# A change to a kernel

A Trainium2 kernel in Tile. Each change is traced through the code before it is run; then its result is given, and at the end why.

## The inputs

From the reference program:

~~~python
D_MODEL = 1024
BATCH = 1
SEQ = 512
DEPTH = 2
CHUNK = 64
N_MEM = 256
D_MIX = D_MODEL
D_A = D_MIX // 2
D_B = D_MIX - D_A
HGRN_KDIM = 128
HGRN_HEADS = D_A // HGRN_KDIM
HGRN_VDIM = D_A // HGRN_HEADS
POOL_WINDOWS = (2, 4, 8, 16)
POOL_GROUPS = len(POOL_WINDOWS)
POOL_CH = D_B // POOL_GROUPS
D_IN = 4 * D_A + D_B
D_FF = ((8 * D_MODEL // 3) + 127) // 128 * 128
XA_HEADS = 4
XA_HEAD_DIM = D_MODEL // XA_HEADS
EPS = 1e-6
kernel_name = 'hymba_hgrn2_pool_macaron_memxattn'
_drawn_inputs = setup_inputs
def setup_inputs(seed: int = 0) -> dict:
    key = jax.random.key(seed)
    ks = jax.random.split(key, 24)
    f32 = jnp.float32
    def nrm(k, shape, scale):
        return jax.random.normal(k, shape, f32) * scale
    def gain(k, shape):
        return 1.0 + 0.1 * jax.random.normal(k, shape, f32)
    L, D, F = DEPTH, D_MODEL, D_FF
    return {
        'x': nrm(ks[0], (BATCH, SEQ, D), 1.0),
        'mem': nrm(ks[1], (BATCH, N_MEM, D), 1.0),
        'ffn1_norm': gain(ks[2], (L, D)),
        'ffn1_w1': nrm(ks[3], (L, D, F), D ** -0.5),
        'ffn1_w3': nrm(ks[4], (L, D, F), D ** -0.5),
        'ffn1_w2': nrm(ks[5], (L, F, D), F ** -0.5),
        'mix_norm': gain(ks[6], (L, D)),
        'w_in': nrm(ks[7], (L, D, D_IN), D ** -0.5),
        'lb_logits': nrm(ks[8], (L, D_A), 1.0),
        'hgrn_norm': gain(ks[9], (L, D_A)),
        'pool_w': nrm(ks[10], (L, POOL_GROUPS, POOL_CH, POOL_CH), POOL_CH ** -0.5),
        'pool_scale': gain(ks[11], (L, D_B)),
        'w_out': nrm(ks[12], (L, D_MIX, D), D_MIX ** -0.5),
        'xa_norm': gain(ks[13], (L, D)),
        'mem_norm': gain(ks[14], (L, D)),
        'xa_wq': nrm(ks[15], (L, D, D), D ** -0.5),
        'xa_wkv': nrm(ks[16], (L, D, 2 * D), D ** -0.5),
        'xa_wo': nrm(ks[17], (L, D, D), D ** -0.5),
        'ffn2_norm': gain(ks[18], (L, D)),
        'ffn2_w1': nrm(ks[19], (L, D, F), D ** -0.5),
        'ffn2_w3': nrm(ks[20], (L, D, F), D ** -0.5),
        'ffn2_w2': nrm(ks[21], (L, F, D), F ** -0.5),
        'final_norm': gain(ks[22], (D,)),
    }
def setup_inputs(seed=0):
    import zlib
    import numpy as np
    out = dict(_drawn_inputs(seed))
    spreads = {}
    factors = {'xa_norm': 4.622, 'mem_norm': 3.164}
    for name, (base, spread) in spreads.items():
        noise = np.random.default_rng([zlib.crc32(name.encode()), seed]).standard_normal(out[name].shape)
        drawn = base * np.exp(spread * noise) if base else spread * noise
        out[name] = __import__('jax').numpy.asarray(drawn.astype(out[name].dtype))
    for name, factor in factors.items():
        out[name] = (out[name] * factor).astype(out[name].dtype)
    return out
~~~

## The kernel

This version passes the check below.

~~~python
from contextlib import ExitStack
import concourse.bass as bass
import concourse.tile as tile
from concourse import mybir
from concourse._compat import with_exitstack
F32 = mybir.dt.float32
F32R = mybir.dt.float32r
I32 = mybir.dt.int32
AF = mybir.ActivationFunctionType
ALU = mybir.AluOpType
AX = mybir.AxisListType
P = 128
D = 1024
T = 512
M = 256
L = 2
NK = D // P
NT = T // P
DA = 512
H = 4
FF = 2816
NJ = FF // P
EPS = 1e-6
XH = 4
XSCALE = 256.0 ** -0.5
SLOTS = 38
PLAIN = 6
PARTS = ((0, 8), (8, 16), (16, 22))
VECS = {"ffn1_norm": 8, "mix_norm": 8, "xa_norm": 8, "mem_norm": 8, "ffn2_norm": 8,
        "hgrn_norm": 4, "pool_scale": 4, "lb_logits": 4}
MASKS = (1, 2, 4, 8, 16, 32)
VROW = {}
NV = 0
for _name, _n in VECS.items():
    VROW[_name] = NV
    NV += L * _n
@with_exitstack
def trunk_kernel(ctx: ExitStack, tc: tile.TileContext, ap: dict, out: bass.AP):
    nc = tc.nc
    pe, act, dve, pool = nc.tensor, nc.scalar, nc.vector, nc.gpsimd
    const = ctx.enter_context(tc.tile_pool(name="const", bufs=1))
    sp = ctx.enter_context(tc.tile_pool(name="sp", bufs=SLOTS))
    tp = ctx.enter_context(tc.tile_pool(name="tp", bufs=2))
    sm = ctx.enter_context(tc.tile_pool(name="sm", bufs=3))
    pacc = ctx.enter_context(tc.tile_pool(name="pacc", bufs=4, space=bass.MemoryType.PSUM))
    pp = ctx.enter_context(tc.tile_pool(name="pp", bufs=4, space=bass.MemoryType.PSUM))
    def acc_tile():
        return pacc.tile([P, 512], F32, tag="acc", name="acc")
    def ps_tile():
        return pp.tile([P, 512], F32, tag="ps", name="ps")
    def h_pair():
        t = s_tile([P, 2, 512], F32R, "h")
        return t[:, 0], t[:, 1]
    def s_tile(shape, dt, name):
        return sp.tile(shape, dt, tag="s", name=name)
    def split(hi, lo, src, scale=None):
        if scale is None:
            act.copy(hi, src)
            dve.tensor_tensor(lo, src, hi.bitcast(F32), op=ALU.subtract)
        else:
            act.activation(hi, src, AF.Copy, scale=scale)
            dve.scalar_tensor_tensor(lo, src, scale, hi.bitcast(F32), op0=ALU.mult, op1=ALU.subtract)
    def mm3(o, a, b, start, stop, more=False):
        pe.matmul(o, a[0], b[0], start=start, stop=False, skip_group_check=more)
        pe.matmul(o, a[0], b[1], start=False, stop=False, skip_group_check=more)
        pe.matmul(o, a[1], b[0], start=False, stop=stop, skip_group_check=more)
    class Weights:
        SPLIT, LOAD = 3, 7
        def __init__(self):
            self.src, self.raw, self.hl, self.at, self.todo = [], {}, {}, 0, []
        def cols(self, w, c):
            self.src.append((w[c], NK, P))
        def block(self, w, c):
            self.src.append((w[c], w[c + 1]))
        def rows(self, w, k, n, lo, hi):
            self.src.append((w.rearrange("(k p) d -> p k d", p=P)[:, k:k + n, lo:hi], n, hi - lo))
        def project(self, w, nk, order=None):
            for half in range(2):
                for g in groups(nk, order):
                    self.rows(w, g[0], len(g), half * 512, (half + 1) * 512)
        def ahead(self, i, n):
            m = 0
            while i < len(self.src) and m < n:
                yield i
                m += 2 if len(self.src[i]) == 2 else 1
                i += 1
        def load(self, i):
            if i in self.raw or i in self.hl:
                return
            if len(self.src[i]) == 2:
                ts = []
                for src in self.src[i]:
                    t = s_tile([P, 1024], F32, "raw")
                    nc.sync.dma_start(t.rearrange("p (a b) -> p a b", b=P), src)
                    ts.append(t)
                self.raw[i] = ts
                return
            src, a, b = self.src[i]
            t = s_tile([P, 1024], F32, "raw")
            tv = t[:, :a * b].rearrange("p (a b) -> p a b", b=b)
            for c in range(0, a, a if i else a // 2):
                ce = c + (a if i else a // 2)
                nc.sync.dma_start(tv[:, c:ce], src[:, c:ce])
            self.raw[i] = t
        def cut(self, i):
            if i in self.hl:
                return
            self.load(i)
            raw = self.raw.pop(i)
            if len(self.src[i]) == 2:
                r1, r2 = raw
                halves = lambda t: (t[:, :512], t[:, 512:])
                a11, a12 = halves(r1)
                a21, a22 = halves(r2)
                pair = lambda: (s_tile([P, 1024], F32R, "whi"), s_tile([P, 1024], F32R, "wlo"))
                h0, l0 = pair()
                split(h0, l0, r1)
                yield
                s1 = s_tile([P, 1024], F32, "wsum")
                dve.tensor_tensor(s1[:, :512], a11, a21, op=ALU.add)
                dve.tensor_tensor(s1[:, 512:], a21, a22, op=ALU.add)
                yield
                h1, l1 = pair()
                split(h1, l1, s1)
                yield
                s2 = s_tile([P, 1024], F32, "wsum")
                dve.tensor_tensor(s2[:, :512], s1[:, 512:], a11, op=ALU.add)
                dve.tensor_tensor(s2[:, 512:], s2[:, :512], a12, op=ALU.add)
                yield
                h2, l2 = pair()
                split(h2, l2, s2)
                yield
                t = s_tile([P, 2, 512], F32R, "w22")
                split(t[:, 0], t[:, 1], a22)
                parts = [*zip(halves(h0) + halves(h1) + halves(h2), halves(l0) + halves(l1) + halves(l2)), (t[:, 0], t[:, 1])]
                self.hl[i] = dict(zip(("a11", "a12", "c1", "s1", "q", "f", "a22"),
                                      [tuple(x.rearrange("p (a b) -> p a b", b=P) for x in p) for p in parts]))
                yield
                return
            _, a, b = self.src[i]
            hi, lo = s_tile([P, 1024], F32R, "whi"), s_tile([P, 1024], F32R, "wlo")
            n = a * b
            step = n if i else n // 2
            for c in range(0, n, step):
                split(hi[:, c:c + step], lo[:, c:c + step], raw[:, c:c + step])
            self.hl[i] = tuple(t[:, :n].rearrange("p (a b) -> p a b", b=b) for t in (hi, lo))
            yield
        def step(self):
            while self.todo:
                if next(self.todo[0], self) is self:
                    self.todo.pop(0)
                else:
                    return
        def first(self):
            self.todo.append(self.cut(0))
            self.step()
        def next(self):
            i = self.at
            self.at += 1
            while self.todo:
                self.step()
            ahead = [*self.ahead(i, self.SPLIT)]
            if i + self.SPLIT == len(self.src) - 1:
                ahead.append(i + self.SPLIT)
            block = len(self.src[i]) == 2
            for j in ahead:
                if j not in self.hl:
                    self.todo.append(self.cut(j))
                    if not block or j == i:
                        while self.todo:
                            self.step()
            for j in self.ahead(i, self.LOAD):
                self.load(j)
            return self.hl.pop(i)
    def groups(nk, order=None):
        order = list(order or range(nk))
        return [order[i:i + 2] for i in range(0, nk, 2)]
    wts = Weights()
    MIX_OUT = [6, 7, 4, 5, 0, 1, 2, 3]
    POOL_ORDER = [3, 2, 1, 0]
    for l in range(L):
        for w1, w3, w2 in (("ffn1_w1", "ffn1_w3", "ffn1_w2"), ("ffn2_w1", "ffn2_w3", "ffn2_w2")):
            for lo, hi in PARTS:
                for j in range(lo, hi):
                    if j < PLAIN:
                        wts.cols(ap[w1][l], j)
                        wts.cols(ap[w3][l], j)
                    elif j % 2 == 0:
                        wts.block(ap[w1][l], j)
                        wts.block(ap[w3][l], j)
                if hi == NJ and w1 == "ffn2_w1" and l == L - 1:
                    for k in [*range(lo, hi)] * 2:
                        wts.rows(ap[w2][l], k, 1, 0, D)
                else:
                    wts.project(ap[w2][l][lo * P:hi * P, :], hi - lo)
            if w1 == "ffn1_w1":
                for c in (4, 5, 6, 7, 0, 1, 2, 3, 12, 13, 14, 15):
                    wts.cols(ap["w_in"][l], c)
                for k in range(0, NK, 2):
                    wts.rows(ap["w_in_v"][l], k, 2, 0, DA)
                for g in POOL_ORDER:
                    wts.cols(ap["w_in"][l], 16 + g)
                wts.project(ap["w_out"][l], NK, MIX_OUT)
                for c in range(NK):
                    wts.cols(ap["xa_wk"][l], c)
                for c in range(NK):
                    wts.cols(ap["xa_wq"][l], c)
                for k in range(NK):
                    wts.rows(ap["xa_wv"][l], k, 1, 0, D)
                wts.project(ap["xa_wo"][l], NK)
    xall = const.tile([P, NK, T], F32, name="xall")
    xT = [xall[:, d] for d in range(NK)]
    vec = const.tile([P, NV], F32, name="vec")
    nc.scalar.dma_start(vec, ap["vec"])
    wts.load(0)
    for c, ce in ((0, 1), (1, 2), (2, 4), (4, 6), (6, 8)):
        nc.sync.dma_start(xall[:, c:ce], ap["x"][:, c:ce])
        if c == 2:
            wts.load(1)
    fixed = const.tile([P, P + 16 + 64 * len(MASKS)], F32, name="fixed")
    nc.sync.dma_start(fixed, ap["fixed"])
    ident = fixed[:, :P]
    cnt = fixed[:, P:P + 16]
    masks = {}
    for i, m in enumerate(MASKS):
        masks[m] = fixed[:, P + 16 + 64 * i:P + 16 + 64 * (i + 1)].bitcast(I32)
    ones = const.tile([P, P], F32, name="ones")
    pool.memset(ones, 1.0)
    ones_r = const.tile([P, P], F32R, name="ones_r")
    act.copy(ones_r, ones)
    nhalf = const.tile([P, 4], F32, name="nhalf")
    pool.memset(nhalf, -0.5)
    def vcol(name, l, i):
        c = VROW[name] + VECS[name] * l + i
        return vec[:, c:c + 1]
    lbt = const.tile([P, L, H], F32, name="lbt")
    olb = const.tile([P, L, H], F32, name="olb")
    def lower_bounds():
        at = VROW["lb_logits"]
        lg = [vec[:, at + l * H:at + (l + 1) * H] for l in range(L)]
        lmx = sm.tile([P, H], F32, tag="lmx", name="lmx", bufs=1)
        le = sm.tile([P, L, H], F32, tag="le", name="le", bufs=1)
        lsum = sm.tile([P, H], F32, tag="lsum", name="lsum", bufs=1)
        dve.tensor_tensor(lmx, lg[0], lg[1], op=ALU.max)
        for l in range(L):
            dve.tensor_tensor(le[:, l], lg[l], lmx, op=ALU.subtract)
        act.activation(le, le, AF.Exp)
        dve.tensor_tensor(lsum, le[:, 0], le[:, 1], op=ALU.add)
        dve.reciprocal(lsum, lsum)
        for l in range(L):
            dve.tensor_tensor(le[:, l], le[:, l], lsum, op=ALU.mult)
        dve.tensor_tensor(lbt[:, 0], le[:, 0], le[:, 0], op=ALU.subtract)
        dve.tensor_tensor(lsum, le[:, 0], le[:, 1], op=ALU.add)
        dve.tensor_tensor(lbt[:, 1], lsum, le[:, 0], op=ALU.subtract)
        dve.tensor_scalar(olb, lbt, -1.0, 1.0, op0=ALU.mult, op1=ALU.add)
    memr = const.tile([P, M], F32, name="memr")
    def prepare_mem():
        mr = [s_tile([P, D], F32, "mraw") for _ in range(2)]
        for i in range(2):
            nc.sync.dma_start(mr[i], ap["mem"][i * P:(i + 1) * P, :])
        yield
        mss = sm.tile([P, 2], F32, tag="mss", name="mss", bufs=1)
        for i in range(2):
            junk = s_tile([P, D], F32, "mjunk")
            act.activation(junk, mr[i], AF.Square, accum_out=mss[:, i:i + 1])
        mrs = sm.tile([P, 2], F32, tag="mrs", name="mrs", bufs=1)
        dve.tensor_scalar(mss, mss, 1.0 / D, EPS, op0=ALU.mult, op1=ALU.add)
        pool.tensor_tensor(mrs, mss, nhalf[:, :2], op=ALU.pow)
        dg = diagonals(mrs, 2)
        yield
        pr = col_to_row(dg, 2)
        act.copy(memr, pr[:, :M])
    def col_rsqrt(sq, inv, tag, tile=acc_tile):
        ps = tile()
        for i in range(NT):
            pe.matmul(ps[:, i:i + 1], sq[:, i * P:(i + 1) * P], ones[:, 0:1], start=True, stop=True)
        v = sm.tile([P, NT], F32, tag="v", name="v")
        dve.tensor_scalar(v, ps[:, :NT], inv, EPS, op0=ALU.mult, op1=ALU.add)
        col = sm.tile([P, NT], F32, tag=tag, name=tag)
        pool.tensor_tensor(col, v, nhalf, op=ALU.pow)
        return col
    def diagonals(col, n=NT):
        dg = s_tile([P, 2, NT, P], F32R, "dg")
        hi = sm.tile([P, NT], F32R, tag="chi", name="chi")[:, :n]
        lo = sm.tile([P, NT], F32, tag="clo", name="clo")[:, :n]
        dve.tensor_copy(hi, col)
        dve.tensor_tensor(lo, col, hi.bitcast(F32), op=ALU.subtract)
        for i in range(n):
            dve.tensor_scalar(dg[:, 0, i], ident, hi[:, i:i + 1].bitcast(F32), None, op0=ALU.mult)
            dve.tensor_scalar(dg[:, 1, i], ident, lo[:, i:i + 1], None, op0=ALU.mult)
        return dg
    def col_to_row(dg, n=NT, tile=acc_tile):
        pr = tile()
        for c in range(2):
            pe.matmul(pr[:, :n * P], ones_r, dg[:, c, :n].rearrange("p a b -> p (a b)"), start=c == 0, stop=c == 1)
        return pr
    class Norm:
        def __init__(self, gain, l, row=True, late=2):
            self.gain, self.l, self.row, self.late = gain, l, row, late
            self.h = [None] * NK
            self.sq = None
            self.ticks = 0
            self.waiting = []
            self.r = self.col = None
        def add(self, d):
            self.part(d)
            self.square(d)
        def part(self, d):
            hi, lo = h_pair()
            split(hi, lo, xT[d], scale=vcol(self.gain, self.l, d))
            self.h[d] = (hi, lo)
        def square(self, d):
            s = tp.tile([P, T], F32, tag="sq", name="sq")
            act.activation(s, xT[d], AF.Square)
            if self.sq is None:
                self.sq = s
            else:
                a = tp.tile([P, T], F32, tag="sqa", name="sqa")
                pool.tensor_tensor(a, self.sq, s, op=ALU.add)
                self.sq = a
        def tick(self):
            self.ticks += 1
            if self.ticks == self.late:
                self.col = col_rsqrt(self.sq, 1.0 / D, "rcol")
                if self.row:
                    self.dg = diagonals(self.col)
            if self.ticks == self.late + 1 and self.row:
                pr = col_to_row(self.dg)
                self.r = tp.tile([P, T], F32, tag="rrow", name="rrow", bufs=1)
                act.copy(self.r, pr)
                for fn in self.waiting:
                    fn()
        def then(self, fn):
            if self.r is None:
                self.waiting.append(fn)
            else:
                fn()
    def project(nk, parts, f, after, order=None, tiles=(ps_tile, acc_tile), between=()):
        gs = groups(nk, order)
        between = list(between)
        late = []
        for half in range(2):
            accs = [tiles[half]() for _ in range(4)]
            for gi, g in enumerate(gs):
                whl = wts.next()
                n = len(g)
                last = gi == len(gs) - 1
                todo = [(c, e) for e in range(n) for c in range(4)]
                if last:
                    todo = [(c, e) for c in range(4) for e in range(n)]
                for c, e in todo:
                    a = (whl[0][:, e, c * P:(c + 1) * P], whl[1][:, e, c * P:(c + 1) * P])
                    mm3(accs[c], a, parts[g[e]], start=gi == 0 and e == 0, stop=last and e == n - 1)
                    if last and e == n - 1:
                        d = half * 4 + c
                        dve.scalar_tensor_tensor(xT[d], accs[c], f, xT[d], op0=ALU.mult, op1=ALU.add)
                        if half:
                            after(d)
                        else:
                            late.append(d)
                if between:
                    between.pop(0)()
                if half:
                    for d in late[:2]:
                        after(d)
                    late = late[2:]
    def col_matmul(ps, parts, n=T):
        whl = wts.next()
        for k in range(NK):
            mm3(ps[:, :n], (whl[0][:, k, :], whl[1][:, k, :]), parts[k], start=k == 0, stop=k == NK - 1)
    HT = T // 2
    class Pairs:
        def __init__(self, norm):
            self.norm = norm
            self.b = {f: tuple(s_tile([P, 4, HT], F32R, f"b{e}") for e in "hl")
                      for f in ("b11", "b21", "b22", "t1", "t2", "t3", "t4")}
            self.open = None
        def operands(self):
            n = self.norm
            top, low = ([s_tile([P, 2, T], F32, x) for _ in range(2)] for x in ("top", "low"))
            def scaled(ts, d0):
                for e in range(4):
                    dve.scalar_tensor_tensor(ts[e // 2][:, e % 2], xT[d0 + e], vcol(n.gain, n.l, d0 + e), n.r,
                                             op0=ALU.mult, op1=ALU.mult)
            def part(ts, half):
                return [t[:, :, half * HT:(half + 1) * HT] for t in ts]
            def cut(f, ts):
                hi, lo = self.b[f]
                if len(ts) == 1:
                    split(hi, lo, ts[0])
                else:
                    for i, t in enumerate(ts):
                        split(hi[:, 2 * i:2 * i + 2], lo[:, 2 * i:2 * i + 2], t)
            def sums(fn, a, b):
                t = s_tile([P, 4, HT], F32, "bsum")
                for i in range(2):
                    fn(t[:, 2 * i:2 * i + 2], a[i], b[i])
                return t
            def less(o, a, b):
                dve.tensor_tensor(o, a, b, op=ALU.subtract)
            def both(o, a, b):
                dve.scalar_tensor_tensor(o, a, -1.0, b, op0=ALU.mult, op1=ALU.subtract)
            two = lambda t: [t[:, 0:2], t[:, 2:4]]
            scaled(top, 0)
            b11, b12 = part(top, 0), part(top, 1)
            cut("b11", b11)
            t1 = sums(less, b11, b12)
            cut("t1", [t1])
            yield
            scaled(low, 4)
            b21, b22 = part(low, 0), part(low, 1)
            cut("b21", b21)
            t2 = sums(both, two(t1), b22)
            cut("t2", [t2])
            yield
            cut("b22", b22)
            cut("t3", [sums(less, b22, b12)])
            yield
            cut("t4", [sums(both, two(t2), b21)])
        def product(self, ps, a, b, start):
            a, b = self.w[a], self.b[b]
            for k in range(4):
                mm3(ps[:, :HT], (a[0][:, k], a[1][:, k]), (b[0][:, k], b[1][:, k]), start=start and k == 0, stop=k == 3,
                    more=not start)
        def keep(self, ps):
            t = tp.tile([P, HT], F32, tag="keep", name="keep", bufs=6)
            act.copy(t, ps[:, :HT])
            return t
        def block(self, out):
            w = wts.next()
            last, self.open = self.open, None
            self.w = w
            z, y, x = ps_tile(), acc_tile(), acc_tile()
            self.product(z, "a11", "b11", True)
            c1 = self.keep(z)
            wts.step()
            if last:
                last[0]()
            self.w = w
            self.product(y, "s1", "t1", True)
            p5 = self.keep(y)
            wts.step()
            self.product(x, "a12", "b21", True)
            out.add(0, 0, x, c1)
            wts.step()
            if last:
                last[1]()
            self.w = w
            self.product(z, "q", "t2", False)
            u = self.keep(z)
            wts.step()
            self.product(y, "f", "b22", False)
            out.add(0, 1, y, u)
            wts.step()
            def third():
                self.w = w
                self.product(z, "c1", "t3", False)
                out.add(1, 1, z, p5)
            def fourth():
                self.w = w
                self.product(z, "a22", "t4", False)
                out.done(z)
            self.open = third, fourth
        def close(self):
            for fn in self.open or ():
                fn()
            self.open = None
    class Gate:
        def __init__(self):
            self.t = [tp.tile([P, T], F32, tag="gate", name="gate", bufs=4) for _ in range(2)]
        def add(self, i, half, ps, t):
            o = self.t[i][:, half * HT:(half + 1) * HT]
            dve.tensor_tensor(o, ps[:, :HT], t, op=ALU.add)
            if half:
                o = self.t[0] if i == 0 else o
                act.activation(o, o, AF.Silu, scale=-1.0 if i else 1.0)
        def done(self, ps):
            act.activation(self.t[1][:, :HT], ps[:, :HT], AF.Silu, scale=-1.0)
    class Up:
        def __init__(self, gate, a):
            self.gate = gate
            self.a = a
            self.t = [tp.tile([P, T], F32, tag="up", name="up", bufs=3) for _ in range(2)]
        def add(self, i, half, ps, t):
            o = self.t[i][:, half * HT:(half + 1) * HT]
            dve.tensor_tensor(o, ps[:, :HT], t, op=ALU.add)
            if i:
                dve.scalar_tensor_tensor(o, o, -1.0, self.gate.t[1][:, HT:], op0=ALU.mult, op1=ALU.mult)
            elif half:
                dve.tensor_tensor(self.t[0], self.t[0], self.gate.t[0], op=ALU.mult)
                split(self.a[0][0], self.a[0][1], self.t[0])
        def done(self, ps):
            dve.scalar_tensor_tensor(self.t[1][:, :HT], ps[:, :HT], -1.0, self.gate.t[1][:, :HT], op0=ALU.mult, op1=ALU.mult)
            split(self.a[1][0], self.a[1][1], self.t[1])
    def ffn(norm, after, start=None, between=None):
        pairs = None
        for lo, hi in PARTS:
            a = []
            for j in range(lo, hi):
                if j >= PLAIN:
                    ahl = s_tile([P, 2, T], F32R, "ahl")
                    a.append((ahl[:, 0], ahl[:, 1]))
                    if j % 2:
                        gate = Gate()
                        pairs.block(gate)
                        pairs.block(Up(gate, a[-2:]))
                        if between:
                            next(between, None)
                    continue
                if start and j < 2:
                    if j == 0:
                        first = start(norm)
                    p1, p3 = first[2 * j:2 * j + 2]
                else:
                    p1, p3 = ps_tile(), None
                    col_matmul(p1, norm.h)
                norm.tick()
                t1 = tp.tile([P, T], F32, tag="gate", name="t1", bufs=4)
                def left(p1=p1, t1=t1):
                    dve.tensor_tensor(t1, p1, norm.r, op=ALU.mult)
                    act.activation(t1, t1, AF.Silu)
                norm.then(left)
                if p3 is None:
                    p3 = ps_tile()
                    col_matmul(p3, norm.h)
                norm.tick()
                t3 = tp.tile([P, T], F32, tag="up", name="t3", bufs=3)
                ahl = s_tile([P, 2, T], F32R, "ahl")
                def right(p3=p3, t1=t1, t3=t3, ahl=ahl):
                    dve.tensor_tensor(t3, p3, norm.r, op=ALU.mult)
                    pool.tensor_tensor(t3, t1, t3, op=ALU.mult)
                    split(ahl[:, 0], ahl[:, 1], t3)
                norm.then(right)
                a.append((ahl[:, 0], ahl[:, 1]))
                if between:
                    next(between, None)
                if j == 1:
                    pairs = Pairs(norm)
                    operands = pairs.operands()
                if j:
                    next(operands, None)
            for _ in operands:
                pass
            pairs.close()
            if hi == NJ and after is None:
                return a
            project(hi - lo, a, 0.5, after if hi == NJ else (lambda d: None), tiles=(acc_tile, ps_tile))
    def mix(l, norm, after):
        f = [s_tile([P, 2, T], F32, "f") for _ in range(2)]
        kg = [s_tile([P, 2, T], F32, "kg") for _ in range(2)]
        q = [s_tile([P, 2, T], F32, "q") for _ in range(2)]
        qf = [s_tile([P, 2, T], F32, "qf") for _ in range(2)]
        atd = [s_tile([P, 2, NT, P], F32, "atd") for _ in range(2)]
        pw = s_tile([P, 4, P], F32, "pw")
        nc.sync.dma_start(pw, ap["pool_w"][l])
        for h in range(H):
            ps = ps_tile()
            col_matmul(ps, norm.h)
            norm.tick()
            def forget(h=h, ps=ps):
                z = tp.tile([P, T], F32, tag="gate", name="z", bufs=4)
                sn = tp.tile([P, T], F32, tag="up", name="sn", bufs=3)
                dve.tensor_tensor(z, ps, norm.r, op=ALU.mult)
                act.activation(sn, z, AF.Sigmoid, scale=-1.0)
                act.activation(z, z, AF.Sigmoid)
                dve.tensor_scalar(f[h // 2][:, h % 2], z, olb[:, l, h:h + 1], lbt[:, l, h:h + 1], op0=ALU.mult, op1=ALU.add)
                dve.tensor_scalar(kg[h // 2][:, h % 2], sn, olb[:, l, h:h + 1], None, op0=ALU.mult)
            norm.then(forget)
        r = norm.r
        for h in range(H):
            ps = ps_tile()
            col_matmul(ps, norm.h)
            dve.tensor_tensor(q[h // 2][:, h % 2], ps, r, op=ALU.mult)
            pool.tensor_tensor(qf[h // 2][:, h % 2], q[h // 2][:, h % 2], f[h // 2][:, h % 2], op=ALU.mult)
        off = [None] * H
        def products(a, b):
            t = tp.tile([P, T], F32, tag="sq", name="qk")
            hl = s_tile([P, 2, T], F32R, "qkp")
            pool.tensor_tensor(t if len(a.shape) == 2 else t.rearrange("p (h n) -> p h n", h=2), a, b, op=ALU.mult)
            split(hl[:, 0], hl[:, 1], t)
            return hl
        def column_sums(ps, hl):
            for c in range(2):
                pe.matmul(ps, ones_r, hl[:, c], start=c == 0, stop=c == 1)
        def place(g, m, ps):
            for hh in range(2):
                o = atd[g][:, hh].rearrange("p i (b e j) -> p i b e j", e=2, j=m)
                src = ps[:, hh * 256:(hh + 1) * 256].rearrange("p (i b j) -> p i b j", i=NT, j=m)
                mk = masks[m].rearrange("p (b j) -> p b j", j=m)
                for i in range(NT):
                    dve.copy_predicated(o[:, i, :, 1, :], mk, src[:, i])
        def levels():
            tot = f
            odd = [qf[g].rearrange("p h (n e) -> p h n e", e=2)[:, :, :, 1] for g in range(2)]
            even = [kg[g].rearrange("p h (n e) -> p h n e", e=2)[:, :, :, 0] for g in range(2)]
            near = [[products(q[g][:, hh], kg[g][:, hh]) for hh in range(2)] + [products(odd[g], even[g])] for g in range(2)]
            yield
            for m in (1, 2, 4, 8, 16, 32, 64, 128, 256):
                nb = T // (2 * m)
                tots = [None, None]
                for g in range(2):
                    if m == 1:
                        for hh in range(2):
                            ps = ps_tile()
                            column_sums(ps, near[g][hh])
                            dve.tensor_tensor(atd[g][:, hh], ps.rearrange("p (i t) -> p i t", t=P),
                                              ident.rearrange("p (o t) -> p o t", o=1).broadcast_to([P, NT, P]), op=ALU.mult)
                            yield
                        ps = ps_tile()
                        column_sums(ps, near[g][2])
                        place(g, m, ps)
                    elif m <= 32:
                        ps = ps_tile()
                        for hh in range(2):
                            for i in range(NT):
                                sl = slice(i * P, (i + 1) * P)
                                rhs = qf[g][:, hh, sl].rearrange("p (b e j) -> p b e j", e=2, j=m)[:, :, 1, :]
                                o = ps[:, (hh * NT + i) * 64:(hh * NT + i + 1) * 64]
                                pe.matmul(o, kg[g][:, hh, sl], rhs, start=True, stop=True)
                        place(g, m, ps)
                    elif m == 64:
                        ps = ps_tile()
                        for hh in range(2):
                            for i in range(NT):
                                a = kg[g][:, hh, i * P:i * P + 64]
                                b = qf[g][:, hh, i * P + 64:(i + 1) * P]
                                pe.matmul(ps[0:64, (hh * NT + i) * 64:(hh * NT + i + 1) * 64], a, b, start=True, stop=True)
                        dve.tensor_copy(atd[g][0:64, :, :, 64:128].rearrange("p h i t -> p (h i) t"),
                                        ps[0:64, :].rearrange("p (x t) -> p x t", t=64))
                    elif m == 128:
                        ps = ps_tile()
                        for hh in range(2):
                            off[2 * g + hh] = s_tile([P, 768], F32, "off")
                            for e in range(2):
                                a = kg[g][:, hh, 2 * e * P:(2 * e + 1) * P]
                                b = qf[g][:, hh, (2 * e + 1) * P:(2 * e + 2) * P]
                                pe.matmul(ps[:, (hh * 2 + e) * P:(hh * 2 + e + 1) * P], a, b, start=True, stop=True)
                        for hh in range(2):
                            act.copy(off[2 * g + hh][:, 0:128], ps[:, hh * 256:hh * 256 + 128])
                            act.copy(off[2 * g + hh][:, 640:768], ps[:, hh * 256 + 128:hh * 256 + 256])
                    else:
                        for hh in range(2):
                            ps = ps_tile()
                            for e in range(2):
                                pe.matmul(ps[:, e * 256:(e + 1) * 256], kg[g][:, hh, e * P:(e + 1) * P],
                                          qf[g][:, hh, 256:512], start=True, stop=True)
                            act.copy(off[2 * g + hh][:, 128:640], ps)
                    if m < 256:
                        tv = tot[g].rearrange("p h (b e) -> p h b e", e=2)
                        kv = kg[g].rearrange("p h (b e j) -> p h b e j", e=2, j=m)
                        qv = qf[g].rearrange("p h (b e j) -> p h b e j", e=2, j=m)
                        for hh in range(2):
                            dve.tensor_tensor(kv[:, hh, :, 0, :], kv[:, hh, :, 0, :],
                                              tv[:, hh, :, 1:2].broadcast_to([P, nb, m]), op=ALU.mult)
                            dve.tensor_tensor(qv[:, hh, :, 1, :], qv[:, hh, :, 1, :],
                                              tv[:, hh, :, 0:1].broadcast_to([P, nb, m]), op=ALU.mult)
                        nt_ = s_tile([P, 2, nb], F32, "tot") if m == 1 else sm.tile([P, 2, nb], F32, tag=f"tot{m}", name="tot", bufs=2)
                        dve.tensor_tensor(nt_, tv[:, :, :, 0], tv[:, :, :, 1], op=ALU.mult)
                        tots[g] = nt_
                    yield
                tot = tots
        lev = levels()
        def step(n=1):
            for _ in range(n):
                next(lev, None)
        step()
        sg = [s_tile([P, 2, T], F32, "sg") for _ in range(2)]
        for h in range(H):
            ps = ps_tile()
            col_matmul(ps, norm.h)
            t1 = tp.tile([P, T], F32, tag="gate", name="gz", bufs=4)
            t3 = tp.tile([P, T], F32, tag="up", name="gs", bufs=3)
            dve.tensor_tensor(t1, ps, r, op=ALU.mult)
            act.activation(t3, t1, AF.Sigmoid)
            pool.tensor_tensor(sg[h // 2][:, h % 2], t1, t3, op=ALU.mult)
            step(2)
        v = [s_tile([P, 2, DA], F32, "v") for _ in range(2)]
        accs = [acc_tile() for _ in range(NT)]
        for k2 in range(NK // 2):
            wh, wl = wts.next()
            for e in range(2):
                k = 2 * k2 + e
                for i in range(NT):
                    sl = slice(i * P, (i + 1) * P)
                    mm3(accs[i], (norm.h[k][0][:, sl], norm.h[k][1][:, sl]), (wh[:, e], wl[:, e]),
                        start=k == 0, stop=k == NK - 1)
            step(2)
        for i in range(NT):
            dve.tensor_scalar(v[i // 2][:, i % 2], accs[i], norm.col[:, i:i + 1], None, op0=ALU.mult)
        parts = [None] * NK
        pts = {}
        for g in POOL_ORDER:
            win = 2 ** (g + 1)
            ps = ps_tile()
            col_matmul(ps, norm.h)
            u, sa, sb = (s_tile([P, 16 + T], F32, x) for x in ("u", "sa", "sb"))
            for t in (u, sa, sb):
                pool.memset(t[:, :16], 0.0)
            dve.tensor_tensor(u[:, 16:], ps, r, op=ALU.mult)
            src, dst, w_ = u, sa, 1
            while w_ < win:
                pool.tensor_tensor(dst[:, 16:], src[:, 16:], src[:, 16 - w_:16 + T - w_], op=ALU.add)
                src, dst = dst, (sb if dst is sa else sa)
                w_ *= 2
            pt = tp.tile([P, T], F32, tag="gate" if g % 2 else "up", name="pt", bufs=4 if g % 2 else 3)
            dve.scalar_tensor_tensor(pt, src[:, 16:], 1.0 / win, u[:, 16:], op0=ALU.mult, op1=ALU.subtract)
            dve.tensor_tensor(pt[:, :win], src[:, 16:16 + win], cnt[:, :win], op=ALU.mult)
            dve.tensor_tensor(pt[:, :win], pt[:, :win], u[:, 16:16 + win], op=ALU.subtract)
            pts[g] = pt
            step(1)
        for _ in lev:
            pass
        def pooled(g):
            ps = ps_tile()
            pe.matmul(ps, pw[:, g], pts[g], start=True, stop=True)
            hi, lo = h_pair()
            split(hi, lo, ps, scale=vcol("pool_scale", l, g))
            parts[4 + g] = (hi, lo)
        o, sq, dg = [None] * H, [None] * H, [None] * H
        def read(h):
            ps = ps_tile()
            d0 = atd[h // 2][:, h % 2]
            vs = [v[i // 2][:, i % 2, h * P:(h + 1) * P] for i in range(NT)]
            col = [0, 384, 640]
            for i in range(NT):
                if i < 3:
                    n = (3 - i) * P
                    pe.matmul(ps[:, (i + 1) * P:], vs[i], off[h][:, col[i]:col[i] + n], start=i == 0, stop=False)
                pe.matmul(ps[:, i * P:(i + 1) * P], vs[i], d0[:, i], start=False, stop=i == NT - 1)
            sq[h] = tp.tile([P, T], F32, tag="sq", name="osq")
            act.activation(sq[h], ps, AF.Square)
            o[h] = tp.tile([P, T], F32, tag="gate" if h % 2 else "up", name="o", bufs=4 if h % 2 else 3)
            dve.scalar_tensor_tensor(o[h], ps, vcol("hgrn_norm", l, h), sg[h // 2][:, h % 2], op0=ALU.mult, op1=ALU.mult)
        def scale(h):
            dg[h] = diagonals(col_rsqrt(sq[h], 1.0 / P, "ocol", ps_tile))
        def emit(h):
            pr = col_to_row(dg[h], tile=ps_tile)
            dve.tensor_tensor(o[h], o[h], pr, op=ALU.mult)
            hi, lo = h_pair()
            split(hi, lo, o[h])
            parts[h] = (hi, lo)
        pooled(3), pooled(2), read(0), pooled(1), read(1), scale(0), pooled(0), read(2), scale(1), emit(0)
        read(3), scale(2), emit(1)
        project(NK, parts, 1.0, after, order=MIX_OUT, tiles=(acc_tile, acc_tile),
                between=[lambda: (scale(3), emit(2)), lambda: emit(3)])
    def xattn(l, norm, after):
        mn = []
        for k2 in range(NK // 2):
            mt = s_tile([P, 2, M], F32, "mt")
            nc.sync.dma_start(mt, ap["memT"][:, 2 * k2:2 * k2 + 2])
            dve.tensor_tensor(mt, mt, memr.rearrange("p (o m) -> p o m", o=1).broadcast_to([P, 2, M]), op=ALU.mult)
            t = s_tile([P, 2, 2, M], F32R, "mn")
            for e in range(2):
                k = 2 * k2 + e
                split(t[:, 0, e], t[:, 1, e], mt[:, e], scale=vcol("mem_norm", l, k))
                mn.append((t[:, 0, e], t[:, 1, e]))
        kT = []
        for c in range(NK):
            ps = ps_tile()
            col_matmul(ps, mn, n=M)
            if c % 2 == 0:
                t = s_tile([P, 2, 2, M], F32R, "kT")
            split(t[:, 0, c % 2], t[:, 1, c % 2], ps[:, :M])
            kT.append((t[:, 0, c % 2], t[:, 1, c % 2]))
            if c % 3 == 2:
                norm.tick()
        qT = []
        for c in range(NK):
            ps = ps_tile()
            col_matmul(ps, norm.h)
            t = s_tile([P, 2, T], F32R, "qT")
            split(t[:, 0], t[:, 1], ps)
            qT.append((t[:, 0], t[:, 1]))
        sr = sm.tile([P, NT], F32, tag="sr", name="sr", bufs=2)
        dve.tensor_scalar(sr, norm.col, XSCALE, None, op0=ALU.mult)
        pr = []
        for i in range(NT):
            sl = slice(i * P, (i + 1) * P)
            pi = s_tile([P, XH, M], F32, "p")
            mx = sm.tile([P, XH], F32, tag="mx", name="mx")
            su = sm.tile([P, XH], F32, tag="su", name="su")
            for hp_ in range(2):
                ps = ps_tile()
                for hh in range(2):
                    h = 2 * hp_ + hh
                    for c in range(2):
                        x = qT[2 * h + c]
                        mm3(ps[:, hh * M:(hh + 1) * M], (x[0][:, sl], x[1][:, sl]), kT[2 * h + c], start=c == 0, stop=c == 1)
                dve.reduce_max(mx[:, 2 * hp_:2 * hp_ + 2], ps.rearrange("p (h m) -> p h m", m=M), axis=AX.X)
                nb_ = mx[:, 2 * hp_:2 * hp_ + 2]
                dve.tensor_scalar(nb_, nb_, sr[:, i:i + 1], -1.0, op0=ALU.mult, op1=ALU.mult)
                for hh in range(2):
                    h = 2 * hp_ + hh
                    act.activation(pi[:, h], ps[:, hh * M:(hh + 1) * M], AF.Exp, bias=mx[:, h:h + 1], scale=sr[:, i:i + 1],
                                   accum_out=su[:, h:h + 1])
            dve.reciprocal(su, su)
            for h in range(XH):
                dve.tensor_scalar(pi[:, h], pi[:, h], su[:, h:h + 1], None, op0=ALU.mult)
            pr.append(pi)
        v = [(s_tile([P, D], F32R, "vh"), s_tile([P, D], F32R, "vl")) for _ in range(2)]
        accs = [acc_tile() for _ in range(4)]
        for k in range(NK):
            wh, wl = wts.next()
            last = k == NK - 1
            for hf in range(2):
                cs = slice(hf * 512, (hf + 1) * 512)
                for i in range(2):
                    sl = slice(i * P, (i + 1) * P)
                    mm3(accs[2 * hf + i], (mn[k][0][:, sl], mn[k][1][:, sl]), (wh[:, 0, cs], wl[:, 0, cs]),
                        start=k == 0, stop=last)
                    if last:
                        split(v[i][0][:, cs], v[i][1][:, cs], accs[2 * hf + i])
        parts = []
        pT = {}
        def turn(h):
            pT[h] = []
            for mc in range(2):
                ps = ps_tile()
                for i in range(NT):
                    pe.transpose(ps[:, i * P:(i + 1) * P], pr[i][:, h, mc * P:(mc + 1) * P], ident)
                t = s_tile([P, 2, T], F32R, "pT")
                split(t[:, 0], t[:, 1], ps)
                pT[h].append((t[:, 0], t[:, 1]))
        def read(h):
            for dc in range(2):
                ps = acc_tile()
                cs = slice(h * 256 + dc * P, h * 256 + (dc + 1) * P)
                for mc in range(2):
                    mm3(ps, (v[mc][0][:, cs], v[mc][1][:, cs]), pT[h][mc], start=mc == 0, stop=mc == 1)
                hi, lo = h_pair()
                split(hi, lo, ps)
                parts.append((hi, lo))
        turn(0), turn(1), read(0), turn(2), read(1), turn(3), read(2), read(3)
        project(NK, parts, 1.0, after)
    def finish(a):
        n = len(a)
        gain = s_tile([P, D], F32, "gain")
        nc.scalar.dma_start(gain, ap["final_norm"].broadcast_to([P, D]))
        y = [s_tile([P, D], F32, "y") for _ in range(NT)]
        ss = sm.tile([P, NT, 2], F32, tag="fss", name="fss", bufs=1)
        for i in range(NT):
            for hf in range(2):
                ps = ps_tile()
                for c in range(4):
                    pe.transpose(ps[:, c * P:(c + 1) * P], xT[hf * 4 + c][:, i * P:(i + 1) * P], ident)
                act.copy(y[i][:, hf * 512:(hf + 1) * 512], ps)
        tiles = (acc_tile, ps_tile)
        for half in range(2):
            mine = (2 * half, 2 * half + 1)
            accs = {(i, hf): tiles[half]() for i in mine for hf in range(2)}
            w = {}
            tail = [[n - 2, n - 1]] if half else [[n - 2], [n - 1]]
            for js in [[j] for j in range(n - 2)] + tail:
                for j in js:
                    w[j] = wts.next()
                for i in mine:
                    sl = slice(i * P, (i + 1) * P)
                    final = half and i == mine[1]
                    for hf in range(2):
                        cs = slice(hf * 512, (hf + 1) * 512)
                        for j in js:
                            mm3(accs[i, hf], (a[j][0][:, sl], a[j][1][:, sl]), (w[j][0][:, 0, cs], w[j][1][:, 0, cs]),
                                start=j == 0, stop=j == n - 1)
                        if js[-1] < n - 1:
                            continue
                        yi = y[i][:, cs]
                        dve.scalar_tensor_tensor(yi, accs[i, hf], 0.5, yi, op0=ALU.mult, op1=ALU.add)
                        sq = tp.tile([P, 512], F32, tag="sq", name="fsq")
                        act.activation(sq, yi, AF.Square, accum_out=ss[:, i, hf:hf + 1])
                        if not final:
                            pool.tensor_tensor(yi, yi, gain[:, cs], op=ALU.mult)
                    if js[-1] < n - 1:
                        continue
                    y0, y1 = y[i][:, :512], y[i][:, 512:]
                    if final:
                        dve.tensor_tensor(y0, y0, gain[:, :512], op=ALU.mult)
                    v = sm.tile([P, 1], F32, tag="fv", name="fv")
                    dve.tensor_tensor(v, ss[:, i, 0:1], ss[:, i, 1:2], op=ALU.add)
                    dve.tensor_scalar(v, v, 1.0 / D, EPS, op0=ALU.mult, op1=ALU.add)
                    col = sm.tile([P, 1], F32, tag="fcol", name="fcol")
                    pool.tensor_tensor(col, v, nhalf[:, 0:1], op=ALU.pow)
                    act.activation(y0, y0, AF.Copy, scale=col)
                    nc.scalar.dma_start(out[0, sl, :512], y0)
                    if final:
                        dve.scalar_tensor_tensor(y1, y1, col, gain[:, 512:], op0=ALU.mult, op1=ALU.mult)
                    else:
                        dve.tensor_scalar(y1, y1, col, None, op0=ALU.mult)
                    nc.sync.dma_start(out[0, sl, 512:], y1)
    norm = Norm("ffn1_norm", 0, late=3)
    wts.first()
    for d in range(NK):
        norm.part(d)
    for d in range(NK):
        norm.square(d)
    def begin(norm):
        ps = [ps_tile(), ps_tile(), ps_tile(), acc_tile()]
        w = {}
        for p, k2 in ((0, 0), (0, 1), (1, 0), (1, 1), (0, 2), (1, 2), (0, 3), (1, 3),
                      (2, 0), (2, 1), (2, 2), (2, 3), (3, 0), (3, 1), (3, 2), (3, 3)):
            if p not in w:
                w[p] = wts.next()
            for k in (2 * k2, 2 * k2 + 1):
                mm3(ps[p], (w[p][0][:, k], w[p][1][:, k]), norm.h[k], start=k == 0, stop=k == NK - 1)
        return ps
    def early():
        mem = prepare_mem()
        next(mem)
        yield
        yield
        lower_bounds()
        yield
        yield from mem
    for l in range(L):
        nxt = Norm("mix_norm", l)
        if l == 0:
            ffn(norm, nxt.add, start=begin, between=early())
        else:
            ffn(norm, nxt.add)
        norm, nxt = nxt, Norm("xa_norm", l, row=False)
        mix(l, norm, nxt.add)
        norm, nxt = nxt, Norm("ffn2_norm", l)
        xattn(l, norm, nxt.add)
        norm = nxt
        if l + 1 < L:
            nxt = Norm("ffn1_norm", l + 1)
            ffn(norm, nxt.add)
            norm = nxt
        else:
            finish(ffn(norm, None))
def _layout(inputs):
    import numpy as np
    a = {n: np.asarray(v) for n, v in inputs.items()}
    def cols(w):
        return w.reshape(L, NK, P, -1, P).transpose(0, 3, 2, 1, 4)
    def parts(x):
        return x.T.reshape(NK, P, -1).transpose(1, 0, 2)
    o = {"x": parts(a["x"][0]), "mem": a["mem"][0], "memT": parts(a["mem"][0])}
    s, t = np.arange(P)[:, None], np.arange(64)[None]
    pairs = [(s // (2 * m) == t // m) & (s // m % 2 == 0) for m in MASKS]
    o["fixed"] = np.concatenate([np.eye(P), np.broadcast_to(1 / np.arange(1, 17), (P, 16))] + pairs, 1).astype("float32")
    o["vec"] = np.concatenate([a[n].reshape(-1, P) for n in VECS]).T
    o["final_norm"] = a["final_norm"].reshape(1, D)
    for n in ("ffn1_w1", "ffn1_w3", "ffn2_w1", "ffn2_w3", "w_in", "xa_wq"):
        o[n] = cols(a[n])
    o["w_in_v"] = a["w_in"][:, :, 2 * DA:3 * DA]
    o["xa_wk"] = cols(a["xa_wkv"][:, :, :D])
    o["xa_wv"] = a["xa_wkv"][:, :, D:]
    o["pool_w"] = a["pool_w"].transpose(0, 2, 1, 3)
    for n in ("ffn1_w2", "ffn2_w2", "w_out", "xa_wo"):
        o[n] = a[n]
    return {n: np.ascontiguousarray(v) for n, v in o.items()}
def kernel(**inputs):
    import concourse.bacc as _bacc
    import concourse.tile as _tile
    from concourse.bass_utils import run_bass_kernel_spmd as _run
    nc = _bacc.Bacc("TRN2", target_bir_lowering=False, num_devices=1)
    arrays, args = {}, {}
    for name, a in _layout(inputs).items():
        arrays[f"in_{name}_dram"] = a
        args[name] = nc.dram_tensor(f"in_{name}_dram", a.shape, mybir.dt.from_np(a.dtype), kind="ExternalInput").ap()
    out = nc.dram_tensor("out_0_dram", (1, T, D), F32, kind="ExternalOutput").ap()
    with _tile.TileContext(nc, schedule_with_timeline_sim=True) as tc:
        trunk_kernel(tc, args, out)
    r = _run(nc, [arrays], core_ids=[0])
    return r.results[0]["out_0_dram"]
~~~

## The check

Each version is built for the chip and then run in the instruction-level simulator with its race detector on. The run must end, and the outputs must be finite and agree with the reference within bounds. A version can fail by a data race, a semaphore race, a deadlock, NaN or inf, wrong values, a read of memory that it has not written, or a refusal by the build. The simulator fills memory that was never written with NaN and refuses most reads of bytes that still belong to an earlier tile. Tile gives a tile its slot at its first write; tiles of one tag take their slots in the order in which the code first writes them, while other ready work may be reordered; a deadlock over slots is found when the kernel is built.

## Change 1, to the kernel above

~~~diff
--- before.py
+++ after.py
@@ -24,7 +24,7 @@
 XH = 4
 XSCALE = 256.0 ** -0.5
 SLOTS = 38
-PLAIN = 6
+PLAIN = 4
 PARTS = ((0, 8), (8, 16), (16, 22))
 VECS = {"ffn1_norm": 8, "mix_norm": 8, "xa_norm": 8, "mem_norm": 8, "ffn2_norm": 8,
         "hgrn_norm": 4, "pool_scale": 4, "lb_logits": 4}
@@ -88,12 +88,15 @@
             if i in self.raw or i in self.hl:
                 return
             if len(self.src[i]) == 2:
-                ts = []
-                for src in self.src[i]:
-                    t = s_tile([P, 1024], F32, "raw")
-                    nc.sync.dma_start(t.rearrange("p (a b) -> p a b", b=P), src)
-                    ts.append(t)
-                self.raw[i] = ts
+                c1, c2 = self.src[i]
+                s1, t1 = s_tile([P, NK, P], F32, "wsum"), s_tile([P, NK, P], F32, "raw")
+                t2 = s_tile([P, 4, P], F32, "raw")
+                nc.sync.dma_start(s1[:, :4], c1[:, :4])
+                nc.sync.dma_start(s1[:, 4:], c2[:, :4])
+                nc.sync.dma_start(t1, c1)
+                nc.sync.dma_start(t2, c2[:, 4:])
+                nc.gpsimd.dma_start(s1, c2, accum_op=ALU.add)
+                self.raw[i] = [t.rearrange("p a b -> p (a b)") for t in (t1, t2, s1)]
                 return
             src, a, b = self.src[i]
             t = s_tile([P, 1024], F32, "raw")
@@ -108,17 +111,12 @@
             self.load(i)
             raw = self.raw.pop(i)
             if len(self.src[i]) == 2:
-                r1, r2 = raw
+                r1, a22, s1 = raw
                 halves = lambda t: (t[:, :512], t[:, 512:])
                 a11, a12 = halves(r1)
-                a21, a22 = halves(r2)
                 pair = lambda: (s_tile([P, 1024], F32R, "whi"), s_tile([P, 1024], F32R, "wlo"))
                 h0, l0 = pair()
                 split(h0, l0, r1)
-                yield
-                s1 = s_tile([P, 1024], F32, "wsum")
-                dve.tensor_tensor(s1[:, :512], a11, a21, op=ALU.add)
-                dve.tensor_tensor(s1[:, 512:], a21, a22, op=ALU.add)
                 yield
                 h1, l1 = pair()
                 split(h1, l1, s1)
~~~

### Trace

1. The hunks in order.
 - Hunk 1: `PLAIN = 6` becomes 4. It alters the `j < PLAIN` test in the weight list and `j >= PLAIN` in `ffn`, so column tiles 4 and 5 move from the plain path to the block path.
 - Hunk 2: `load` of a block now creates three tag-"s" tiles: `s1` [P, 8, 128], `t1` [P, 8, 128] and `t2` [P, 4, 128]. Four sync-queue DMAs fill them, and one gpsimd DMA with `accum_op=ALU.add` adds into `s1`. `self.raw[i]` holds three flat views.
 - Hunk 3: `cut` unpacks `r1, a22, s1`. The names `a21`, `r2`, two vector adds and one `yield` go away.

2. Weight order under hunk 1. In part (0, 8), j = 0..3 append `cols` twice each, and j = 4 and 6 append `block(w1, j)` and `block(w3, j)`. In `ffn`, j = 0..3 take `col_matmul` (or `begin`, which takes four entries for j = 0, 1). Then j = 5 and j = 7 call `pairs.block` twice each. That gives 8 + 4 entries on both sides, in the same order. Parts (8, 16) and (16, 22) have even starts and are untouched. The order agrees.

3. Values of the sum tile. `s1[:, :4] <- c1[:, :4]` is a11 and `s1[:, 4:] <- c2[:, :4]` is a21. Adding all of `c2` (a21 in chunks 0..3, a22 in 4..7) gives a11+a21 and a21+a22. The deleted adds gave `a11 + a21` in `[:512]` and `a21 + a22` in `[512:]`. These match. `s2` still reads `s1[:, 512:]`, a11 and a12, which are all present, and a22 is the 512-column view of `t2`. Nothing left in `cut` names `a21` or `r2`.

4. Is the accumulating DMA legal and ordered? The Trainium skill's DMA page ties per-element accumulate to the GpSimd queue, and the line uses `nc.gpsimd.dma_start`. There is no cast: both sides are F32. The destination names each element once. The same page warns that an accumulate reads its destination and writes later, so the earlier DMA's semaphore must be waited on. Both base writes go to the tile `s1` through tracked views, and the accumulate touches the same tile, so Tile gives it a dependency on both. The split that reads `s1` depends on the accumulate. This closes on the tile tracking.

5. Removed `yield`. `step` uses `next(self.todo[0], self)`, so a shorter generator is popped sooner. `next` drains `todo` before `self.hl.pop(i)`, so no product can run ahead of its cut weights. This closes.

6. `between` in `ffn` for l = 0. Previously there were six plain trips and one block trip, which is 7 calls. Now there are 4 plain trips (j = 0..3) and block trips at j = 5 and 7, which is 6 in part one, and more in later parts. `early` needs five calls to run out: three yields of its own, one inside `mem`, then the end. `lower_bounds` and `memr` still come before `mix`. This closes.

7. The norm row. `operands` uses `n.r`. Each plain j ticks twice. With `late=3`, `r` is set on tick 4, which is the second tick of j = 1, before `operands` is first advanced at the end of j = 1. With `late=2` it is set on tick 3. This closes.

8. The operand generator itself. `Pairs.__init__` only calls `s_tile` for the fourteen tiles of b11, b21, b22, t1, t2, t3 and t4; it writes none. The writes are in `operands`:
 - segment 1: `cut("b11", ...)`, `cut("t1", ...)`, `yield`;
 - segment 2: `cut("b21", ...)`, `cut("t2", ...)`, `yield`;
 - segment 3: `cut("b22", ...)`, `cut("t3", ...)`, `yield`;
 - segment 4: `cut("t4", [sums(both, two(t2), b21)])`, end.
 Four advances are needed to write all seven pairs. The line that advances is `if j: next(operands, None)`, at the end of a plain trip. With PLAIN = 6 it ran at j = 1, 2, 3, 4 and 5, so t4 was written at j = 4. With PLAIN = 4 it runs at j = 1, 2 and 3 only, which leaves segment 4 unrun.

9. Does anything else run segment 4 before the first use of t4? For j >= PLAIN the trip ends in `continue`, which skips the `next(operands, None)` line. The drain `for _ in operands: pass` stands after the whole `for j in range(lo, hi)` loop, so in part one it runs after j = 7. Is t4 used by then, given that `fourth` is deferred? At j = 5, `pairs.block(gate)` has `last = None` and stores `self.open = third, fourth`. Then `pairs.block(Up(...))` takes `last` and calls `last[0]()`, which reads c1 and t3 (written in segment 3). Later it calls `last[1]()`, which runs `self.product(z, "a22", "t4", False)`. `product` issues `mm3` with `b = self.b["t4"]`, so twelve matmuls read the hi and lo tiles of t4.

10. No instruction before these matmuls writes either t4 tile. At j = 7 two more `fourth` calls read them, and only the drain after the loop emits the split. Tile derives dependencies from code order, so the later split is a write after a read and cannot supply the earlier matmul. Its operand has no written bytes, and no slot from a first write either. This holds for every `ffn` call, beginning with layer 0.

11. The slots of tag "s". Loading a block now holds three slots instead of two until its cut, and `wsum` is held from the load onward. Could 38 slots run out first? The order of loads and releases across part one is too entangled for a firm total here, and t4's pair takes its slots at a first write that follows its readers. A slot deadlock is therefore possible but not shown.

12. Weighing. Hunks 2 and 3 give the right sums and a legal accumulate queue. Hunk 1 takes away the fourth advance of `operands`, so t4 is read by the first `fourth()` at j = 5 before anything writes it. That is certain on every schedule. A slot deadlock, or the build objecting to a tile with no written slot, ranks below it. The forecast is a failure by a read of memory that was never written.

Verdict before the run: it reads memory that it has not written, or goes out of bounds (chance of passing: 3 in 100).

### Result

The version failed with a data race.

~~~text
RaceCondition: Single-core race (core 0)
READ(bh_358) without proper synchronization with prior op WRITE(raw_695) that updates DMAHW2_49 to 80, but this READ only waited on DMAHW2_49 >= 64. The prior op is SDMA packets on HWDGE queue of SP (qSPDynamicHW) engines 0,1,2,3,4,5,6,7,8,9,10,11,12,13,14,15 (#33 on engine 0).
Prior Instruction I-696 :  SP DMACopy wait:S[PE_49]>=281 out=[dt.float32@raw_695_set:[[1024, 128], [512, 2], [1, 512]]] in=[dt.float32@in_ffn1_w2_dram_set:[[1024, 128], [131072, 2], [1, 512]]] queue=qSPDynamicHW mode=Copy oob_is_err=True cce_op=AluOpType.bypass single_packet=False ant_dge_precooked=True  update:S[DMAHW2_49]+=16
Current Instruction I-766 :  PE Matmult wait:S[DVE_49]>=94 out=[dt.float32@ps_603_set:[[512, 128], [1, 256]]] in=[dt.float32r@bh_358_set:[[1024, 128], [1, 256]], dt.float32r@w22_496_set:[[1024, 128], [1, 128]]] start_tensor_calc=False stop_tensor_calc=False tile_size=(128, 128) tile_position=(0, 0) 
~~~

## Trying a fix

Steps 8 to 10 found it. I-766 is the a22 by t4 product in `fourth`: w22_496 is a22, and bh_358 is the unwritten high tile of t4. With no write to track, nothing keeps its bytes from raw_695, hence 64 waited against 80. Segment 4 needs its advance before j = 5.

~~~diff
--- before.py
+++ after.py
@@ -505,4 +505,5 @@
                         if between:
                             next(between, None)
+                    next(operands, None)
                     continue
                 if start and j < 2:
~~~

The trip j = 4 now runs segment 4, the place it had with PLAIN = 6, so both t4 tiles are written before any `fourth` call; later advances find it exhausted. In exchange for t4's two slots, the two low tiles and the t2 sum are released before j = 5, not after j = 7. About 36 of 38 slots are live at that point. The accumulating DMA and the bounds under more block products remain the risk. Chance of passing: 84 in 100.

The patched version passed the check.

The run confirms that t4's split, emitted before its first reader, removes the fault, and that 38 slots and the bounds hold. The estimate of about 36 live slots is not measured, and the patched version was not run on a chip. The patch cures the fault and gives up no part of the change. The late drain stays and finds nothing to do; draining `operands` ahead of the first block would serve too.

## Why change 1 failed

The deciding rule is code order: Tile orders a read after writes already traced, and t4's split was not yet traced when `fourth` ran. With `PLAIN = 6` the advance at j = 4 protected the read. The overlapping load is likely one that the Up block's own `wts.next()` issues. A chip would be harmed: the matmuls would multiply by bytes that are not t4 (not run).

The trace in hindsight. Steps 8 to 10 found the cause; the misstep is in steps 10 and 12. Step 10 says "no slot from a first write either", and step 12 makes that a failure by "a read of memory that was never written". It was assumed that an unwritten operand must meet the unwritten-memory check first. Nobody asked which bytes the operand would name and who else was writing them.

The printed code gave the warning. t4 shares tag "s" and its 38 slots with every `raw` tile. In the Up block `w = wts.next()` issues a new load shortly before `last[1]()`: three block entries count 2 + 2 + 2 of `LOAD`'s 7, so the look-ahead reaches the first `ffn1_w2` rows. An operand with no tracked producer is unordered against such a DMA too, so a race was at least as open. Which check speaks first depends on the slot, which the print does not fix.

Step 11's slot deadlock did not occur: such a deadlock is found when the kernel is built, and change 1 was built and reached the race detector; the patched version, with the same loads and `SLOTS = 38`, builds and passes too.

To carry over. When a change shortens the trips that advance a generator of operand writes, count its advances against the first consumer, deferred calls included. If a reader comes first in a pool whose slots other tiles reuse, weigh a race with whatever DMA or engine writes those bytes beside an unwritten read.
